# A change to a kernel

A Trainium2 kernel in raw Bass. Each change is traced through the code before it is run; then its result is given, and at the end why.

## The inputs

From the reference program:

~~~python
D_MODEL = 1024
BATCH = 1
SEQ = 512
DEPTH = 2
RET_HEADS = 4
RET_QK_DIM = D_MODEL // RET_HEADS
RET_V_DIM = 2 * RET_QK_DIM
RET_QK_W = RET_HEADS * RET_QK_DIM
RET_V_W = RET_HEADS * RET_V_DIM
RET_CHUNK = 128
ROPE_BASE = 10000.0
SB_HEADS = 16
SB_DIM = 64
SB_W = SB_HEADS * SB_DIM
SB_BLOCK = 128
D_FF = 4 * D_MODEL
N_MOD = 6
EPS = 1e-6
GN_EPS = 1e-5
IN_SPLITS = (RET_QK_W, RET_QK_W, RET_V_W, RET_V_W, SB_W, SB_W, SB_W, D_MODEL, D_MODEL)
IN_W = sum(IN_SPLITS)
kernel_name = "hybrid_retention_stickbreaking_gated_block"
_drawn_inputs = setup_inputs
def setup_inputs(seed: int = 0) -> dict:
    key = jax.random.key(seed)
    ks = jax.random.split(key, 16)
    f32 = jnp.float32
    def w(k, shape, fan_in):
        return jax.random.normal(k, shape, f32) * (fan_in ** -0.5)
    def gain(k, shape):
        return 1.0 + 0.02 * jax.random.normal(k, shape, f32)
    return {
        "x": jax.random.normal(ks[0], (BATCH, SEQ, D_MODEL), f32),
        "c": jax.random.normal(ks[1], (BATCH, D_MODEL), f32),
        "norm_mix_g": gain(ks[2], (DEPTH, D_MODEL)),
        "w_in": w(ks[3], (DEPTH, D_MODEL, IN_W), D_MODEL),
        "w_ret_out": w(ks[4], (DEPTH, RET_V_W, D_MODEL), RET_V_W),
        "w_sb_out": w(ks[5], (DEPTH, SB_W, D_MODEL), SB_W),
        "w_mix_out": w(ks[6], (DEPTH, D_MODEL, D_MODEL), D_MODEL),
        "norm_mlp_g": gain(ks[7], (DEPTH, D_MODEL)),
        "w_up": w(ks[8], (DEPTH, D_MODEL, D_FF), D_MODEL),
        "w_down": w(ks[9], (DEPTH, D_FF, D_MODEL), D_FF),
        "w_ada": w(ks[10], (DEPTH, D_MODEL, N_MOD * D_MODEL), D_MODEL),
        "b_ada": 0.02 * jax.random.normal(ks[11], (DEPTH, N_MOD * D_MODEL), f32),
        "final_g": gain(ks[12], (D_MODEL,)),
    }
def setup_inputs(seed=0):
    import zlib
    import numpy as np
    out = dict(_drawn_inputs(seed))
    spreads = {}
    factors = {'norm_mix_g': 3.283, 'norm_mlp_g': 2.876, 'final_g': 2.878}
    for name, (base, spread) in spreads.items():
        noise = np.random.default_rng([zlib.crc32(name.encode()), seed]).standard_normal(out[name].shape)
        drawn = base * np.exp(spread * noise) if base else spread * noise
        out[name] = __import__('jax').numpy.asarray(drawn.astype(out[name].dtype))
    for name, factor in factors.items():
        out[name] = (out[name] * factor).astype(out[name].dtype)
    return out
~~~

## The kernel

This version passes the check below. Parts that the changes do not touch are left out, as marked.

~~~python
import math
from contextlib import ExitStack
import numpy as np
import concourse.bass as bass
from concourse import mybir
P = 128
D = 1024
SEQ = 512
DEPTH = 2
KT = D // P
TB = SEQ // P
UNIT = 256
# ... lines 13 to 16 left out
D_FF = 4096
QUARTERS = D_FF // D
# ... lines 19 to 30 left out
MIX = SB_OUT + 4
MLP = MIX + 4
# ... lines 33 to 48 left out
OFF = [0, 512, 1024, 896]
WID = [SEQ - P * j for j in range(TB)]
# ... lines 51 to 53 left out
HALVES = (slice(0, HALF), slice(HALF, SEQ))
NORM_STEPS = 2 * KT
# ... lines 56 to 58 left out
RET_UNITS = 6
KH = KT // 2
WHOLE = slice(0, KT)
K_HALVES = (slice(0, KH), slice(KH, KT))
# ... lines 63 to 75 stand in the diff
    layer, at = divmod(2 * pair + unit, LAYER_UNITS)
    return layer * (LAYER_UNITS - SEVENS) + sum(not is_seven(n) for n in range(at))
def low_order(layer):
    order, pair = [], layer * LAYER_PAIRS
    for unit in range(LAYER_UNITS):
# ... lines 81 to 84 left out
class Chain:
    def __init__(self, eng, sem):
        self.eng, self.sem, self.base, self.count = eng, sem, 0, 0
    def mark(self, ins):
        ins.then_inc(self.sem, 1)
# ... lines 90 to 95 left out
def hybrid_trunk(nc, x, c, norm_mix_g, w_in, w_ret_out, w_sb_out, w_mix_out, norm_mlp_g,
# ... lines 97 to 102 left out
    with ctx:
        def sb(name, shape, dt=f32):
            return ctx.enter_context(nc.sbuf_tensor(name, shape, dt))
        def sem(name):
            return ctx.enter_context(nc.semaphore(name))
        x_T = sb("x_T", [P, KT, SEQ])
        h_hi = sb("h_hi", [P, KT, SEQ], f32r)
        h_lo = sb("h_lo", [P, KT, SEQ], f32r)
        y_base = nc.sbuf_base
        y_hi = sb("y_hi", [P, KT, SEQ], f32r)
        y_lo = sb("y_lo", [P, KT, SEQ], f32r)
# ... lines 114 to 132 left out
        wx_hi, wx_lo = (nc.alloc_sbuf_tensor_at(name, [P, 3, PAIRS, P], f32r, offset=ya_base + 4 * 3 * PAIRS * P * i)
# ... lines 134 to 143 left out
        before = sb("before", [P, P + 1])
# ... lines 145 to 205 left out
        def raw_block(s):
            return w_raw[:, s, :, :].rearrange("p k n -> p (k n)").rearrange("p (i q n) -> p q i n", i=PAIRS, q=4)
        A11, A21, A12, A22 = range(4)
        proj = ctx.enter_context(nc.psum_tensor("proj", [P, 2, SEQ], f32))
        att = ctx.enter_context(nc.psum_tensor("att", [P, 6, SEQ], f32))
# ... lines 211 to 214 left out
        def chain_bank(q):
            return att[:, q % 2, 0:HALF]
        FIRST_TILE, FIFTH = att[:, 2, :], att[:, 3, 0:HALF]
# ... lines 218 to 226 stand in the diff
            return att[:, 2 + g % 2, 0:HALF]
        def tail_late(j):
            return att[:, TAIL_BANKS[j], 0:HALF]
        def turned_out(t, half):
            return att[:, (2, 0)[t - 1] + half, :] if t in (1, 2) else proj[:, half, :]
# ... lines 232 to 268 left out
        x_normed, h_half, h_ready = sem("x_normed"), sem("h_half"), sem("h_ready")
# ... lines 270 to 282 left out
        u_ready, u_half, u_split = sem("u_ready"), sem("u_half"), sem("u_split")
# ... lines 284 to 286 left out
        h_summed, t_made, t_half, t_ready = sem("h_summed"), sem("t_made"), sem("t_half"), sem("t_ready")
        b12_copied, tu_made, tu_half, tu_ready = sem("b12_copied"), sem("tu_made"), sem("tu_half"), sem("tu_ready")
        x_added = sem("x_added")
        sums_made, seven_hi, seven_lo, sums_lo = (
            sem("sums_made"), sem("seven_hi"), sem("seven_lo"), sem("sums_lo"))
        made = [None] + [sem(f"made{n}") for n in range(1, 8)]
        first_copied, sixth_copied, fifth_copied = sem("first_copied"), sem("sixth_copied"), sem("fifth_copied")
        u_relued = sem("u_relued")
# ... lines 295 to 299 left out
        block = ctx.enter_context(nc.Block())
# ... lines 301 to 367 left out
        def _(pool):
# ... lines 369 to 388 left out
            def seven_low(layer, unit):
# ... lines 390 to 393 left out
                for k in range(0, KT, 2):
                    ins = pool.tensor_tensor(w_lo[:, 2 * s, k:k + 2, :], w_raw[:, s, k:k + 2, 0:P],
                                             w_hi[:, 2 * s, k:k + 2, :], ALU.subtract)
                ins.then_inc(seven_lo, 1)
                pool.wait_ge(seven_hi, 5 * q + 2)
                for i in range(0, PAIRS, 2):
                    ins = pool.tensor_tensor(wx_lo[:, 0, i:i + 2, :], second[:, i:i + 2, :],
                                             wx_hi[:, 0, i:i + 2, :], ALU.subtract)
                ins.then_inc(seven_lo, 1)
                pool.wait_ge(seven_hi, 5 * q + 3)
                for i in range(0, PAIRS, 2):
                    ins = pool.tensor_tensor(w_lo[:, 2 * s + 1, 2 * i:2 * i + 4:2, :], third[:, i:i + 2, :],
                                             w_hi[:, 2 * s + 1, 2 * i:2 * i + 4:2, :], ALU.subtract)
                ins.then_inc(seven_lo, 1)
                pool.wait_ge(seven_hi, 5 * q + 4)
                pool.wait_ge(sums_made, 4 * q + 4)
                for k in range(1, KT, 4):
                    ins = pool.tensor_tensor(w_lo[:, 2 * s + 1, k:k + 3:2, :], w_raw[:, s, k:k + 3:2, P:2 * P],
                                             w_hi[:, 2 * s + 1, k:k + 3:2, :], ALU.subtract)
                ins.then_inc(lo_ready, 4)
            for layer in range(DEPTH):
                for unit, j, ks in low_order(layer):
# ... lines 416 to 422 left out
                    for k in range(ks.start, ks.stop, 2):
                        ins = pool.tensor_tensor(w_lo[:, slot, k:k + 2, :], w_raw[:, s, k:k + 2, P * j:P * (j + 1)],
                                                 w_hi[:, slot, k:k + 2, :], ALU.subtract)
                    ins.then_inc(lo_ready, (ks.stop - ks.start) // KH)
        @block.scalar
        def _(act):
# ... lines 429 to 443 left out
            for k in range(KT):
                if k % 2:
                    act.wait_ge(x_turned, k + 1)
                    act.activation(x_T[:, k, :], att[:, k % 6, :], ACT.Copy).then_inc(x_ready, 1)
# ... lines 448 to 451 left out
            def split_weights(pair, unit, j, part_of=None):
                s = unit % 2
                if part_of != 1:
                    act.wait_ge(raw_in[s], 16 * (pair + unit // 2 + 1))
                ks = slice(0, KT) if part_of is None else slice(KT // 2 * part_of, KT // 2 * (part_of + 1))
                ins = act.activation(w_hi[:, 2 * s + j, ks, :], w_raw[:, s, ks, P * j:P * (j + 1)], ACT.Copy)
                if part_of != 0:
                    ins.then_inc(hi_ready, 2)
            def split_half(pair, unit, j, kh):
# ... lines 461 to 463 left out
                act.activation(w_hi[:, 2 * s + j, ks, :], w_raw[:, s, ks, P * j:P * (j + 1)],
                               ACT.Copy).then_inc(hi_ready, 1)
            def seven_split(layer, f, j, which):
                s, slot = j % 2, 2 * (j % 2)
                q = seven(layer, f, j)
                if which == 0:
                    act.wait_ge(raw_in[s], 16 * (layer * LAYER_PAIRS + 4 * f + (MLP + j) // 2 + 1))
                    ins = act.activation(w_hi[:, slot, :, :], w_raw[:, s, :, 0:P], ACT.Copy)
                elif which == 1:
                    act.wait_ge(sums_made, 4 * q + 2)
                    ins = act.activation(wx_hi[:, 0, :, :], raw_block(s)[:, A21, :, :], ACT.Copy)
                elif which == 2:
# ... lines 476 to 482 stand in the diff
            def products(pair, unit, j):
                act.wait_ge(proj_done, 2 * plain(pair, unit) + j + 1)
            def added(pair, unit, half):
# ... lines 486 to 491 left out
            def copy_rows(i):
                act.wait_ge(rows_done, i + 1)
                cols = P * FIRST_PIECES[i][2]
                act.activation(row_sum[:, i % 2, 0:cols], att[:, 4 + i % 2, 0:cols], ACT.Copy).then_inc(rows_copied, 1)
# ... lines 496 to 531 left out
            def high_half(n, g):
# ... lines 533 to 535 left out
                act.wait_ge(x_normed, NORM_STEPS * n + g + 1)
# ... lines 537 to 578 left out
            def copy_ada(layer, i, batch):
                act.wait_ge(ada_added, 6 * layer + 3 * i + batch + 1)
                act.activation(ada_rows[:, :], att[:, ADA_BANK, 0:UNIT], ACT.Copy).then_inc(ada_copied, 1)
            def sigmoid(dst, src):
                ins = act.activation(dst, src, ACT.Sigmoid)
                act.preload_act_table_set(EXP_LN)
                return ins
            for layer in range(DEPTH):
# ... lines 587 to 689 left out
                def head_pair_out(n, tile):
                    act.wait_ge(sb_done, n + 1)
                    act.activation(y_hi[:, tile, :], att[:, SB_OUT_BANK:SB_OUT_BANK + 1, :], ACT.Copy).then_inc(sb_half, 1)
# ... lines 693 to 704 left out
                def group(pair, g, at, last):
                    n = 8 * layer + 2 * g
                    logs(n)
                    for half in range(2):
                        act.wait_ge(gate_used, 8 * layer + 2 * g + half + 1)
                        products(pair, at, half)
                        act.activation(gate_t, proj[:, half, :], ACT.Sigmoid).then_inc(bank_free[half], 1)
# ... lines 712 to 730 left out
                    if last:
                        products(pair, at + 2, 0)
                        act.activation(sg[:, 2, :], proj[:, 0, :], ACT.Sigmoid).then_inc(bank_free[0], 1)
                        split_weights(pair, at + 4, 0)
                        products(pair, at + 2, 1)
                        act.activation(sg[:, 3, :], proj[:, 1, :], ACT.Sigmoid).then_inc(bank_free[1], 1)
# ... lines 737 to 757 left out
                for m in range(4):
                    for half in range(2):
                        act.wait_ge(merged_sum, KT * layer + 2 * m + half + 1)
                        act.activation(h_hi[:, 2 * m + half, :], merged_t[:, half, :], ACT.Copy).then_inc(merged_half, 1)
# ... lines 762 to 769 left out
                def split_t(which):
                    act.wait_ge(t_made, 4 * layer + which + 1)
                    act.activation(t_hi[:, which, :, :], t_sum[:, which, :, :], ACT.Copy).then_inc(t_half, 1)
                def split_tu(f, which):
                    n = (QUARTERS - 1) * layer + f
                    act.wait_ge(tu_made, 4 * PAIRS * n + 4 * (PAIRS - 1) + which + 1)
                    act.activation(tu_hi[which], tu_sum[which], ACT.Copy).then_inc(tu_half, 1)
                def high_u(f, k):
                    act.wait_ge(u_ready, KT * (4 * layer + f) + k + 1)
                    if k % 2 == 0 and f < QUARTERS - 1:
                        act.activation(tu_sum[T3][:, k // 2, :], u_bank(0)[:, HALF:SEQ], ACT.Copy).then_inc(b12_copied, 1)
                    act.activation(y_hi[:, k, :], u_bank(k), ACT.Copy).then_inc(u_half, 1)
                def relu_second(q):
                    act.wait_ge(made[4], q + 1)
                    act.wait_ge(joined_22, q + 1)
# ... lines 785 to 791 stand in the diff
                        elif which in (0, 4):
                            split_weights(pair, MLP + j + 1, which // 4)
# ... lines 794 to 800 stand in the diff
                    act.wait_ge(made[1], q + 1)
                    if q > 0:
                        act.wait_ge(joined_11, q)
                    act.activation(relu_t[:, 0, 0:HALF], chain_bank(q), ACT.Copy).then_inc(first_copied, 1)
                    act.wait_ge(made[5], q + 1)
                    if q > 0:
                        act.wait_ge(joined_22, q)
                    act.activation(fifth, FIFTH, ACT.Copy).then_inc(fifth_copied, 1)
                    ahead(1)
                    ahead(2)
                    if after_up:
                        relu_second(q - 1)
                    elif after_seven:
                        act.wait_ge(made[4], q)
                    ahead(4)
                    act.wait_ge(made[6], q + 1)
                    if q > 0:
                        act.wait_ge(joined_12, q)
                    act.activation(relu_t[:, 0, HALF:SEQ], chain_bank(q), ACT.Copy).then_inc(sixth_copied, 1)
                    if after_up:
                        high_u(f, 2 * j - 1)
                    act.wait_ge(made[3], q + 1)
                    ahead(3)
                    if up:
                        act.wait_ge(joined_11, q + 1)
                        act.wait_ge(joined_12, q + 1)
# ... lines 827 to 833 stand in the diff
                            k = 2 * m + half
# ... lines 835 to 862 stand in the diff
                    split_tu(f, T2)
                    seven_split(layer, f, DOWN + 1, 3)
                    split_tu(f, T3)
                    split_tu(f, T4)
                    for d in (1, 2, 3):
                        seven_unit(pair, f, DOWN + d)
                def last_down(pair, f):
                    q = seven(layer, f, DOWN - 1)
                    high_u(f, KT - 2)
                    act.wait_ge(made[7], q + 1)
                    split_weights(pair, MLP + DOWN + 1, 0)
# ... lines 874 to 899 left out
        def _(pe):
# ... lines 901 to 940 left out
            def first_products(ks, js=(0, 1)):
                for j in js:
# ... lines 943 to 945 left out
                    for k in ks:
                        if j == js[0]:
                            pe.wait_ge(h_ready, 2 * (k + 1))
# ... lines 949 to 1154 left out
            for layer in range(DEPTH):
# ... lines 1156 to 1274 left out
                for m in range(6):
                    hi, lo, unit = (y_hi, y_lo, SB_OUT + m) if m < 4 else (h_hi, h_lo, SB_OUT + m)
                    tile_ready = {0: lambda k: pe.wait_ge(sb_ready, 8 * layer + k + 2),
                                  4: lambda k: pe.wait_ge(merged_ready, KT * layer + k + 1)}.get(m)
# ... lines 1279 to 1281 left out
                def half_product(n, w, at, rows, bank, begins, ends):
# ... lines 1283 to 1286 left out
                    last.then_inc(made[n], 1)
# ... lines 1288 to 1298 left out
                def tile_read(f, j, tile):
                    if j < DOWN:
                        pe.wait_ge(u_ready, KT * (4 * layer + f) + 2 * j + tile + 1)
                    else:
                        pe.wait_ge(x_added, 2 * (DOWN_SEVENS * layer + DOWN_RANK[8 * f + j]) + tile + 1)
# ... lines 1304 to 1310 stand in the diff
                    wait_t(f, j, T4)
                    pe.wait_ge(lo_ready, 8 * pair + 4 * (MLP + j) + 4 + LO_CREDIT)
                    pe.wait_ge(joined_22, q + 1)
                    half_product(4, wide, in_slot(2 * s + 1, 1), t_block(j < DOWN, T4), chain_bank(q), False, True)
# ... lines 1315 to 1339 stand in the diff
                    pe.wait_ge(first_copied, q + 1)
                    half_product(6, wx, in_extra(1), t_block(up, T2), chain_bank(q), False, False)
                    pe.wait_ge(fifth_copied, q + 1)
# ... lines 1343 to 1351 stand in the diff
                    pe.wait_ge(sixth_copied, q + 1)
                    pe.wait_ge(seven_lo, 3 * q + 3)
                    half_product(7, wide, in_slot(2 * s + 1, 0), t_block(up, T3), chain_bank(q), False, False)
                def quarter(pair, f):
# ... lines 1356 to 1365 stand in the diff
                            continue
                        for half in range(2):
# ... lines 1368 to 1374 stand in the diff
                if layer < DEPTH - 1:
                    tail_units(2 * layer + 2, first + 4 * (QUARTERS - 1), MLP + 6, y_hi, y_lo, at_layer)
                else:
                    final_unit(first + 4 * (QUARTERS - 1), MLP + 7, y_hi, y_lo, at_layer)
            n = 2 * DEPTH
            for k in range(KT):
                if k == KT // 2:
                    final_mean_square(1, at_layer)
                for t in (2, 3):
                    if t == 3 and k % 4 == 0:
                        pe.wait_ge(*((y_stored_dve, 1) if k == 0 else (y_stored, 1)))
                    if k >= 6:
                        pe.wait_ge(x_normed, NORM_STEPS * n + k + 3)
# ... lines 1388 to 1391 left out
        def _(dve):
# ... lines 1393 to 1424 left out
            def weigh_rows(acc, raw, done):
                own.link(dve.tensor_scalar(acc, raw[:, 0, :], c_act[:, 0:1], None, ALU.mult))
                for k in range(1, KT):
                    ins = dve.scalar_tensor_tensor(acc, raw[:, k, :], c_act[:, k:k + 1], acc, ALU.mult, ALU.add)
                    if k < KT - 1:
                        own.link(ins)
                    else:
                        ins.then_inc(done, 1)
# ... lines 1433 to 1439 left out
            def take_first(i):
# ... lines 1441 to 1443 left out
                if which == 0:
                    ins = dve.tensor_tensor(n_shift[:, cols], att[:, 1, cols], mod[:, cols], ALU.add)
                else:
                    scale = slice(KT + tile, KT + tile + n)
                    own.link(dve.scalar_tensor_tensor(mod[:, scale], att[:, 1, scale], 1.0, mod[:, scale], ALU.add, ALU.add))
                    ins = dve.tensor_tensor(n_scale[:, cols], mod[:, scale], vecs[:, 1, cols], ALU.mult)
                ins.then_inc(first_taken, 1)
                dve.wait_ge(first_taken, i + 1)
            def first_scale(k):
                if k == 0:
                    dve.wait_ge(rstd_ready, 2)
                if k >= 2:
                    dve.wait_ge(h_ready, 2 * (k - 1))
                dve.scalar_tensor_tensor(att[:, 2 + k % 2, :], x_T[:, k, :], n_scale[:, k:k + 1], att[:, 0, :],
                                         ALU.mult, ALU.mult).then_inc(x_normed, 2)
            def first_low(k):
                dve.wait_ge(h_half, 2 * (k + 1))
                dve.scalar_tensor_tensor(h_lo[:, k, :], att[:, 2 + k % 2, :], n_shift[:, k:k + 1], h_hi[:, k, :],
                                         ALU.add, ALU.subtract).then_inc(h_ready, 2)
            def first_rooted(k):
                dve.tensor_tensor(x_rooted[:, k - 4, :], x_T[:, k, :], att[:, 0, :], ALU.mult).then_inc(x_normed, 2)
            def first_whole(k):
                if k >= 6:
                    dve.wait_ge(h_ready, 2 * (k - 1))
# ... lines 1468 to 1502 left out
            def take_ada(layer, i, batch):
# ... lines 1504 to 1508 left out
                ins = dve.tensor_tensor(cols, cols, turned, ALU.add)
                ins.then_inc(ada_taken, 1)
                dve.wait_ge(ada_taken, 6 * layer + 3 * i + batch + 1)
            def products(pair, unit, half):
                dve.wait_ge(proj_done, 2 * plain(pair, unit) + half + 1)
# ... lines 1514 to 1547 left out
            def add_part(n, k, t, pair, unit, gate_col):
# ... lines 1549 to 1554 left out
                ins = dve.scalar_tensor_tensor(x, proj[:, j, HALVES[0]] if m == 0 else tail_late(j), gate, x,
# ... lines 1556 to 1621 left out
            for layer in range(DEPTH):
                first = layer * LAYER_PAIRS
                dve.sem_inc(ada_summed, ADA_CREDIT)
                for i in range(RET_LOOPS):
                    pair = first + RET_PAIRS * i
                    for h in range(2):
# ... lines 1628 to 1664 left out
                        for n, j in enumerate((0, 1, 3, 2)):
                            dve.wait_ge(probs_half, 4 * head + n + 1)
                            ins = dve.tensor_tensor(p_lo[:, OFF[j]:OFF[j] + WID[j]], p_ret[:, OFF[j]:OFF[j] + WID[j]],
# ... lines 1668 to 1727 left out
                def log_weights(n, a):
# ... lines 1729 to 1733 left out
                    dve.tensor_tensor(logits[:, a, :], scores_of(a), logits[:, a, :],
                                      ALU.subtract).then_inc(logits_ready, 1)
# ... lines 1736 to 1738 left out
                def low_output(n, tile):
                    dve.wait_ge(sb_half, n + 1)
                    dve.tensor_tensor(y_lo[:, tile, :], att[:, SB_OUT_BANK:SB_OUT_BANK + 1, :], y_hi[:, tile, :],
                                      ALU.subtract).then_inc(sb_ready, 1)
# ... lines 1743 to 1792 left out
                for m in range(6):
                    for half in range(2):
                        k = 2 * (m % 4) + half
                        if m < 4:
# ... lines 1797 to 1802 left out
                            dve.tensor_tensor(h_lo[:, k, :], merged_t[:, half, :], h_hi[:, k, :],
                                              ALU.subtract).then_inc(merged_ready, 1)
# ... lines 1805 to 1808 left out
                def sum_h(i):
                    dve.tensor_tensor(h_sum[:, 2 * i:2 * i + 2, :], h_hi[:, 2 * i:2 * i + 2, :], h_lo[:, 2 * i:2 * i + 2, :],
                                      ALU.add).then_inc(h_summed, 1)
                def sum_t(which):
                    b11, b12, b21, b22 = (h_sum[:, odd:KT:2, HALVES[tokens]] for odd in range(2) for tokens in range(2))
                    t = [t_sum[:, n, :, :] for n in range(4)]
                    if which == T1:
                        dve.wait_ge(h_summed, PAIRS * (layer + 1))
                    elif which in (T2, T4):
                        dve.wait_ge(t_made, 4 * layer + which)
                    b, a = ((b12, b11), (b22, t[T1]), (b22, b12), (b21, t[T2]))[which]
                    dve.tensor_tensor(t[which], b, a, ALU.subtract).then_inc(t_made, 1)
                def low_t(which):
                    dve.wait_ge(t_half, 4 * layer + which + 1)
                    dve.tensor_tensor(t_lo[:, which, :, :], t_sum[:, which, :, :], t_hi[:, which, :, :],
                                      ALU.subtract).then_inc(t_ready, 1)
                def sum_weights_13(f, j):
                    q, s, block = seven(layer, f, j), j % 2, raw_block(j % 2)
                    dve.wait_ge(raw_in[s], 16 * (first + 4 * f + (MLP + j) // 2 + 1))
                    if q > 0:
                        dve.wait_ge(seven_lo, 3 * q)
                    dve.tensor_tensor(third, block[:, A11, :, :], block[:, A21, :, :], ALU.subtract).then_inc(sums_made, 1)
                    dve.tensor_tensor(block[:, A21, :, :], block[:, A21, :, :], block[:, A22, :, :],
                                      ALU.add).then_inc(sums_made, 1)
# ... lines 1833 to 1846 stand in the diff
                    dve.tensor_tensor(y_lo[:, k, :], u_bank(k), y_hi[:, k, :], ALU.subtract).then_inc(u_split, 1)
                def sum_tu(f, i, which, u):
                    n = 4 * PAIRS * ((QUARTERS - 1) * layer + f) + 4 * i
                    t = [t[:, i, :] for t in tu_sum]
                    early, late = HALVES
                    if which == T1:
                        a, b = t[T3], u[:, early]
                    elif which == T2:
                        dve.wait_ge(tu_made, n + 1)
                        a, b = u[:, late], t[T1]
                    elif which == T3:
                        a, b = u[:, late], t[T3]
                    else:
                        dve.wait_ge(tu_made, n + 2)
                        a, b = u[:, early], t[T2]
                    dve.tensor_tensor(t[which], a, b, ALU.subtract).then_inc(tu_made, 1)
                def low_tu(f, which):
                    n = (QUARTERS - 1) * layer + f
                    dve.wait_ge(tu_half, 4 * n + which + 1)
                    if which == T2:
# ... lines 1867 to 1877 stand in the diff
                    dve.wait_ge(fifth_copied, q + 1)
                    dve.tensor_tensor(att[:, q % 2, HALF:SEQ], fifth, chain_bank(q), ALU.add).then_inc(joined_22, 1)
                def first_of_u(f, m):
                    low_u(f, 2 * m)
                    if f < QUARTERS - 1:
                        dve.wait_ge(b12_copied, PAIRS * ((QUARTERS - 1) * layer + f) + m + 1)
                        sum_tu(f, m, T1, u_bank(0))
                def second_of_u(f, m):
                    low_u(f, 2 * m + 1)
                    if f < QUARTERS - 1:
                        for which in (T2, T3, T4):
                            sum_tu(f, m, which, u_bank(1))
                def add_tile(f, j, tile):
                    q, k = seven(layer, f, j), 2 * (j - DOWN) + tile
                    bank = att[:, q % 2, :] if tile else FIRST_TILE
                    if tile:
                        dve.wait_ge(made[4], q + 1)
# ... lines 1895 to 1897 left out
                        dve.wait_ge(joined_12, q + 1)
                    dve.scalar_tensor_tensor(x_T[:, k, :], bank, mod[:, ds(gates + KT * GATE2 + k, 1)],
                                             x_T[:, k, :], ALU.mult, ALU.add).then_inc(x_added, 1)
# ... lines 1901 to 1914 stand in the diff
                        sum_weights_24(nf, nj)
                    if after_up:
                        first_of_u(*before)
                        square_second(*before)
                        second_of_u(*before)
                    elif after_down:
# ... lines 1921 to 1930 stand in the diff
                                      ALU.add).then_inc(joined_11, 1)
                    dve.wait_ge(made[3], q + 1)
                    dve.wait_ge(sixth_copied, q + 1)
                    dve.tensor_tensor(FIRST_TILE[:, HALF:SEQ], relu_t[:, 0, HALF:SEQ], FIFTH,
# ... lines 1935 to 1972 stand in the diff
                    low_tu(f, T3)
                    seven_unit(f, DOWN + 1)
                    for half in range(2):
                        add_to_x(pair, MLP + DOWN, half, half, gates + KT * GATE2)
                    seven_unit(f, DOWN + 2)
                    seven_unit(f, DOWN + 3)
                def last_down(pair, f):
                    square_first(f, 3)
                    join_22(seven(layer, f, 3))
                    first_of_u(f, 3)
# ... lines 1983 to 2005 left out
    half = RET_QK // 2
# ... lines 2007 to 2029 left out
~~~

## The check

Each version is built for the chip and then run in the instruction-level simulator with its race detector on. The run must end, and the outputs must be finite and agree with the reference within bounds. A version can fail by a data race, a semaphore race, a deadlock, NaN or inf, wrong values, a read of memory that it has not written, or a refusal by the build. The simulator fills memory that was never written with NaN and refuses most reads of bytes that still belong to an earlier tile.

## Change 1, to the kernel above

~~~diff
--- before.py
+++ after.py
@@ -63,13 +63,16 @@
 PAIRS = KT // 2
 T1, T2, T3, T4 = range(4)
 DOWN = 4
-SEVEN_UNITS = ([8 * f + m for f in range(1, QUARTERS) for m in range(DOWN)]
+SEVEN_UNITS = ([DOWN - 1] + [8 * f + m for f in range(1, QUARTERS) for m in range(DOWN)]
                + [8 * f + DOWN + d for f in range(QUARTERS - 1) for d in (1, 2, 3)])
 SEVEN_RANK = {unit: rank for rank, unit in enumerate(sorted(SEVEN_UNITS))}
 DOWN_RANK = {unit: rank for rank, unit in enumerate(sorted(u for u in SEVEN_UNITS if u % 8 >= DOWN))}
 SEVENS, DOWN_SEVENS = len(SEVEN_RANK), len(DOWN_RANK)
 def is_seven(unit):
     return unit - MLP in SEVEN_RANK
+UP_RANK = {unit: rank for rank, unit in enumerate(sorted(u for u in SEVEN_UNITS if u % 8 < DOWN))}
+def up_seven(layer, f, m):
+    return len(UP_RANK) * layer + UP_RANK[8 * f + m]
 def seven(layer, f, j):
     return SEVENS * layer + SEVEN_RANK[8 * f + j]
 def plain(pair, unit):
@@ -218,9 +221,9 @@
         def u_bank(k):
             return att[:, 4 + k % 2, :]
         def first_u(k):
-            return att[:, (4, 0, 2, 0)[k // 2] + k % 2, :]
-        def sums_24(j):
-            return (proj[:, :, :] if 1 <= j < DOWN else att[:, 4:6, :]).rearrange("p a (i n) -> p a i n", i=PAIRS)
+            return att[:, (4, 0, 4)[k // 2] + k % 2, :]
+        def sums_24(f, j):
+            return (att[:, 2:4, :] if f == 0 and j < DOWN else proj[:, :, :] if 1 <= j < DOWN else att[:, 4:6, :]).rearrange("p a (i n) -> p a i n", i=PAIRS)
         def rstd_of(t):
             return att[:, t, 0:HALF]
         def scaled(g):
@@ -476,7 +479,7 @@
                     ins = act.activation(w_hi[:, slot + 1, 0:KT:2, :], third, ACT.Copy)
                 elif which == 3:
                     act.wait_ge(sums_made, 4 * q + 4)
-                    ins = act.activation(wx_hi[:, 1:3, :, :], sums_24(j), ACT.Copy)
+                    ins = act.activation(wx_hi[:, 1:3, :, :], sums_24(f, j), ACT.Copy)
                 else:
                     ins = act.activation(w_hi[:, slot + 1, 1:KT:2, :], w_raw[:, s, 1:KT:2, P:2 * P], ACT.Copy)
                 ins.then_inc(seven_hi, 1)
@@ -785,7 +788,8 @@
                     act.activation(relu_t[:, 1, :], att[:, q % 2, :], ACT.Relu).then_inc(u_relued, 1)
                 def seven_unit(pair, f, j):
                     q, up = seven(layer, f, j), j < DOWN
-                    after_up, after_seven = 1 <= j < DOWN, j != DOWN + 1
+                    after_seven = is_seven(MLP + 8 * f + j - 1)
+                    after_up = after_seven and 1 <= j < DOWN
                     def ahead(which):
                         if is_seven(MLP + 8 * f + j + 1):
                             seven_split(layer, f + (j + 1) // 8, (j + 1) % 8, which)
@@ -794,7 +798,7 @@
                     if after_seven:
                         act.wait_ge(made[7], q)
                     else:
-                        products(pair, MLP + DOWN, 1)
+                        products(pair, MLP + j - 1, 1)
                     ahead(0)
                     if after_up:
                         high_u(f, 2 * j - 2)
@@ -827,7 +831,7 @@
                         act.activation(relu_t[:, 0, :], FIRST_TILE, ACT.Relu).then_inc(u_relued, 1)
                 def up(pair, f):
                     for m in range(DOWN):
-                        if f > 0:
+                        if is_seven(MLP + 8 * f + m):
                             seven_unit(pair, f, m)
                             continue
                         for half in range(2):
@@ -835,28 +839,33 @@
                             products(pair, MLP + m, half)
                             act.activation(relu_t[:, half, :], proj[:, half, :], ACT.Relu).then_inc(bank_free[half], 1)
                             act.wait_ge(bank_free[half], plain(pair, MLP + m) + 2)
-                            if k == 6:
-                                act.wait_ge(tu_made, 4 * (PAIRS * (QUARTERS - 1) * layer + 2))
+                            if k == 4:
+                                act.wait_ge(tu_made, 4 * (PAIRS * (QUARTERS - 1) * layer + 1))
                             act.activation(first_u(k), relu_t[:, half, :], ACT.Square).then_inc(u_ready, 1)
                             act.wait_ge(u_ready, KT * 4 * layer + k + 1)
                             if half == 0:
                                 act.activation(tu_sum[T3][:, m, :], first_u(k)[:, HALF:SEQ], ACT.Copy).then_inc(b12_copied, 1)
                             act.activation(y_hi[:, k, :], first_u(k), ACT.Copy).then_inc(u_half, 1)
-                            if m < 3:
-                                split_weights(pair, MLP + m + 2, half)
-                            if m >= 2:
-                                split_t(2 * (m - 2) + half)
+                            if m == 0:
+                                split_weights(pair, MLP + 2, half)
+                            elif k == 3:
+                                seven_split(layer, 0, 3, 0)
+                                split_t(T1)
+                                split_t(T2)
+                                split_t(T3)
+                                split_t(T4)
+                            elif k == 4:
+                                for which in (1, 2, 4):
+                                    seven_split(layer, 0, 3, which)
+                            elif k == 5:
+                                seven_split(layer, 0, 3, 3)
                 def down(pair, f):
                     q = seven(layer, f, DOWN + 1)
-                    if f > 0:
-                        high_u(f, KT - 2)
-                        act.wait_ge(made[7], q)
-                        seven_split(layer, f, DOWN + 1, 0)
-                        relu_second(q - 1)
-                        high_u(f, KT - 1)
-                    else:
-                        seven_split(layer, f, DOWN + 1, 0)
-                        act.wait_ge(t_made, 4 * (layer + 1))
+                    high_u(f, KT - 2)
+                    act.wait_ge(made[7], q)
+                    seven_split(layer, f, DOWN + 1, 0)
+                    relu_second(q - 1)
+                    high_u(f, KT - 1)
                     for which in (1, 2, 4):
                         seven_split(layer, f, DOWN + 1, which)
                     split_tu(f, T1)
@@ -1304,7 +1313,7 @@
                 def wait_t(f, j, which):
                     if j == DOWN + 1:
                         pe.wait_ge(tu_ready, 4 * ((QUARTERS - 1) * layer + f) + which + 1)
-                    elif f == 1 and j == 0:
+                    elif f == 0 and j == DOWN - 1:
                         pe.wait_ge(t_ready, 4 * layer + which + 1)
                 def fourth(pair, f, j):
                     q, s = seven(layer, f, j), j % 2
@@ -1315,25 +1324,26 @@
                 def seven_unit(pair, f, j):
                     q, s, up = seven(layer, f, j), j % 2, j < DOWN
                     pe.wait_ge(seven_lo, 3 * q + 1)
-                    if j == DOWN + 1 and f == 0:
-                        pe.wait_ge(tu_made, 4 * (PAIRS * (QUARTERS - 1) * layer + PAIRS))
-                    if j >= 2 and j != DOWN + 1 and j != DOWN + 2:
+                    if f == 0 and j == DOWN - 1:
+                        pe.wait_ge(tu_made, 4 * (PAIRS * (QUARTERS - 1) * layer + 2))
+                    elif j in (0, 1):
+                        tile_read(f - 1, DOWN + 2 + j, 1)
+                    elif j == DOWN + 1 or j == DOWN + 2:
+                        if f > 0 or j == DOWN + 2:
+                            tile_read(f, j - 3, 1)
+                    else:
                         tile_read(f, j - 2, 1)
-                    elif j == 0:
-                        tile_read(f - 1, DOWN + 2, 1)
-                    elif j == 1:
-                        tile_read(f - 1, DOWN + 3, 1)
-                    elif f > 0:
-                        tile_read(f, j - 3, 1)
                     half_product(1, wide, in_slot(2 * s, 0), block_of(up, 0, 0), chain_bank(q), True, False)
                     wait_t(f, j, T1)
                     pe.wait_ge(seven_lo, 3 * q + 2)
                     if q > 0:
                         pe.wait_ge(joined_12, q)
+                    if f == 0 and j == DOWN - 1:
+                        pe.wait_ge(sums_lo, q + 1)
                     half_product(5, wx, in_extra(0), t_block(up, T1), FIFTH, True, False)
                     if j == 0:
                         fourth(pair - 4, f - 1, DOWN + 3)
-                    elif j != DOWN + 1:
+                    elif is_seven(MLP + 8 * f + j - 1):
                         fourth(pair, f, j - 1)
                     wait_t(f, j, T2)
                     pe.wait_ge(sums_lo, q + 1)
@@ -1343,9 +1353,9 @@
                     half_product(3, wx, in_extra(2), block_of(up, 1, 1), FIFTH, False, True)
                     if j == 0:
                         tile_read(f - 1, DOWN + 3, 0)
-                    elif j != DOWN + 1:
+                    elif is_seven(MLP + 8 * f + j - 1):
                         tile_read(f, j - 1, 0)
-                    elif f > 0:
+                    elif j == DOWN + 1:
                         tile_read(f, DOWN - 1, 0)
                     half_product(2, wide, in_slot(2 * s, 1), block_of(up, 1, 0), FIRST_TILE[:, 0:HALF], True, True)
                     wait_t(f, j, T3)
@@ -1356,10 +1366,10 @@
                     for m in range(DOWN):
                         if m == f == 0:
                             normed_unit(2 * layer + 1, pair, MLP, at_mlp)
-                        elif f == 0:
+                        elif is_seven(MLP + 8 * f + m):
+                            seven_unit(pair, f, m)
+                        else:
                             whole_unit(pair, MLP + m, h_hi, h_lo)
-                        else:
-                            seven_unit(pair, f, m)
                     for m in range(4 if f < QUARTERS - 1 else 2 if layer < DEPTH - 1 else 3):
                         if is_seven(MLP + 8 * f + DOWN + m):
                             seven_unit(pair, f, DOWN + m)
@@ -1368,7 +1378,7 @@
                             begins = m == half == 0
                             half_unit(pair, MLP + DOWN + m, half, y_hi, y_lo,
                                       (lambda k: pe.wait_ge(u_split, KT * (4 * layer + f) + k + 1)) if begins else None,
-                                      (lambda: fourth(pair, f, DOWN - 1)) if begins and f > 0 else None, 2)
+                                      (lambda: fourth(pair, f, DOWN - 1)) if begins else None, 2)
                 for f in range(QUARTERS - 1):
                     quarter(first + 4 * f, f)
                 quarter(first + 4 * (QUARTERS - 1), QUARTERS - 1)
@@ -1833,14 +1843,14 @@
                 def sum_weights_24(f, j):
                     q, block = seven(layer, f, j), raw_block(j % 2)
                     dve.wait_ge(sums_made, 4 * q + 2)
-                    dve.tensor_tensor(sums_24(j)[:, 0, :, :], block[:, A21, :, :], block[:, A11, :, :],
+                    dve.tensor_tensor(sums_24(f, j)[:, 0, :, :], block[:, A21, :, :], block[:, A11, :, :],
                                       ALU.subtract).then_inc(sums_made, 1)
                     dve.wait_ge(sums_made, 4 * q + 3)
-                    dve.tensor_tensor(sums_24(j)[:, 1, :, :], block[:, A12, :, :], sums_24(j)[:, 0, :, :],
+                    dve.tensor_tensor(sums_24(f, j)[:, 1, :, :], block[:, A12, :, :], sums_24(f, j)[:, 0, :, :],
                                       ALU.subtract).then_inc(sums_made, 1)
                 def low_sums(f, j):
                     dve.wait_ge(seven_hi, 5 * seven(layer, f, j) + 5)
-                    dve.tensor_tensor(wx_lo[:, 1:3, :, :], sums_24(j), wx_hi[:, 1:3, :, :],
+                    dve.tensor_tensor(wx_lo[:, 1:3, :, :], sums_24(f, j), wx_hi[:, 1:3, :, :],
                                       ALU.subtract).then_inc(sums_lo, 1)
                 def low_u(f, k):
                     dve.wait_ge(u_half, KT * (4 * layer + f) + k + 1)
@@ -1867,11 +1877,11 @@
                         dve.wait_ge(tu_made, 4 * PAIRS * (n + 1))
                     dve.tensor_tensor(tu_lo[which], tu_sum[which], tu_hi[which], ALU.subtract).then_inc(tu_ready, 1)
                 def square_first(f, m):
-                    dve.wait_ge(u_relued, 2 * (4 * ((QUARTERS - 1) * layer + f - 1) + m) + 1)
+                    dve.wait_ge(u_relued, 2 * up_seven(layer, f, m) + 1)
                     dve.tensor_tensor(u_bank(0), relu_t[:, 0, :], FIRST_TILE, ALU.mult).then_inc(u_ready, 1)
                 def square_second(f, m):
                     q = seven(layer, f, m)
-                    dve.wait_ge(u_relued, 2 * (4 * ((QUARTERS - 1) * layer + f - 1) + m) + 2)
+                    dve.wait_ge(u_relued, 2 * up_seven(layer, f, m) + 2)
                     dve.tensor_tensor(u_bank(1), relu_t[:, 1, :], att[:, q % 2, :], ALU.mult).then_inc(u_ready, 1)
                 def join_22(q):
                     dve.wait_ge(made[7], q + 1)
@@ -1901,14 +1911,15 @@
                 def seven_unit(f, j):
                     q = seven(layer, f, j)
                     nf, nj = f + (j + 1) // 8, (j + 1) % 8
-                    before_seven, after_up = is_seven(MLP + 8 * nf + nj), 1 <= j < DOWN
+                    before_seven, after_seven = is_seven(MLP + 8 * nf + nj), is_seven(MLP + 8 * f + j - 1)
                     before = (f, j - 1) if j > 0 else (f - 1, 7)
-                    after_down = not after_up and j != DOWN + 1
+                    after_up = after_seven and 1 <= j < DOWN
+                    after_down = after_seven and not after_up
                     if after_up:
                         square_first(*before)
                     elif after_down:
                         add_tile(*before, 0)
-                    if j != DOWN + 1:
+                    if after_seven:
                         join_22(q - 1)
                     if before_seven:
                         sum_weights_13(nf, nj)
@@ -1921,10 +1932,6 @@
                         add_tile(*before, 1)
                     if j == DOWN + 1:
                         low_tu(f, T4)
-                    if f == 0 and j >= DOWN + 2:
-                        low_t(j - DOWN - 1)
-                    elif f == 1 and j == 0:
-                        low_t(T4)
                     dve.wait_ge(made[2], q + 1)
                     dve.wait_ge(first_copied, q + 1)
                     dve.tensor_tensor(FIRST_TILE[:, 0:HALF], relu_t[:, 0, 0:HALF], FIRST_TILE[:, 0:HALF],
@@ -1935,38 +1942,53 @@
                                       ALU.add).then_inc(joined_12, 1)
                     if before_seven:
                         low_sums(nf, nj)
+                def first_pairs(*pairs):
+                    for i in pairs:
+                        dve.wait_ge(b12_copied, PAIRS * (QUARTERS - 1) * layer + i + 1)
+                        for which in range(4):
+                            sum_tu(0, i, which, first_u(2 * i + (which > T1)))
+                def first_low_u(k):
+                    dve.wait_ge(u_half, KT * 4 * layer + k + 1)
+                    dve.tensor_tensor(y_lo[:, k, :], first_u(k), y_hi[:, k, :], ALU.subtract).then_inc(u_split, 1)
+                def first_up():
+                    dve.wait_ge(h_ready, NORM_STEPS * (2 * layer + 2))
+                    for i in range(PAIRS):
+                        sum_h(i)
+                    first_low_u(0)
+                    sum_t(T1)
+                    first_low_u(1)
+                    sum_t(T2)
+                    sum_t(T3)
+                    first_low_u(2)
+                    sum_t(T4)
+                    first_pairs(0)
+                    sum_weights_13(0, 3)
+                    first_low_u(3)
+                    first_pairs(1)
+                    sum_weights_24(0, 3)
+                    low_t(T1)
+                    low_t(T2)
+                    first_low_u(4)
+                    low_sums(0, 3)
+                    low_t(T3)
+                    first_low_u(5)
+                    first_pairs(2)
+                    low_t(T4)
+                    seven_unit(0, 3)
                 def up(f):
-                    for m in range(DOWN):
-                        if f > 0:
+                    if f == 0:
+                        first_up()
+                    else:
+                        for m in range(DOWN):
                             seven_unit(f, m)
-                            continue
-                        for half in range(2):
-                            k = 2 * m + half
-                            if m == 1:
-                                sum_h(2 * half)
-                                sum_h(2 * half + 1)
-                            elif m == 2:
-                                sum_t(2 * half)
-                                sum_t(2 * half + 1)
-                            elif k == KT - 1:
-                                sum_weights_13(0, DOWN + 1)
-                                low_t(T1)
-                                sum_weights_24(0, DOWN + 1)
-                            dve.wait_ge(u_half, KT * 4 * layer + k + 1)
-                            dve.tensor_tensor(y_lo[:, k, :], first_u(k), y_hi[:, k, :], ALU.subtract).then_inc(u_split, 1)
-                            for i in {5: (0, 1), 6: (2,), 7: (3,)}.get(k, ()):
-                                dve.wait_ge(b12_copied, PAIRS * (QUARTERS - 1) * layer + i + 1)
-                                for which in range(4):
-                                    sum_tu(0, i, which, first_u(2 * i + (which > T1)))
                 def down(pair, f):
-                    if f > 0:
-                        square_first(f, 3)
-                        join_22(seven(layer, f, 3))
-                        sum_weights_13(f, DOWN + 1)
-                        first_of_u(f, 3)
-                        square_second(f, 3)
-                        second_of_u(f, 3)
-                        sum_weights_24(f, DOWN + 1)
+                    square_first(f, 3)
+                    join_22(seven(layer, f, 3))
+                    sum_weights_13(f, DOWN + 1)
+                    first_of_u(f, 3)
+                    square_second(f, 3)
+                    second_of_u(f, 3)
+                    sum_weights_24(f, DOWN + 1)
                     low_tu(f, T1)
                     low_tu(f, T2)
                     low_sums(f, DOWN + 1)
~~~

### Trace

1. The diff, hunk by hunk.
- `SEVEN_UNITS` gains `DOWN - 1` = 3, so unit 3 of quarter 0 becomes a seven-product unit. `UP_RANK` and `up_seven` are new.
- `first_u` maps k//2 = 0, 1, 2 to banks 4, 0, 4 of `att`. `sums_24(f, j)` uses `att[:, 2:4, :]` for f == 0, j < 4.
- Scalar: `seven_split`, `seven_unit` (`after_seven`, `after_up`, `products(..., j - 1, 1)`), `up`, and `down` without its f == 0 branch.
- PE: `wait_t`, `seven_unit` waits, `fourth` conditions, `quarter`.
- Vector: `sum_weights_24`, `low_sums`, `square_*`, `seven_unit`, `first_pairs`, `first_low_u`, `first_up`, `up`, `down`.

2. Ranks. Before, up sevens were f = 1..3, m = 0..3 (12) and down sevens f = 0..2, d = 1..3 (9), 21 in all. Now there are 22 per layer. Sorted: 3, 5, 6, 7, 8, 9 and so on, so `seven(0,0,3)` = 0, `seven(0,0,5)` = 1, `seven(0,1,0)` = 4. `UP_RANK` is 3→0, 8→1, ..., 13 per layer. `LAYER_UNITS - SEVENS` falls by one, and `plain` is computed from it. Is parity used with `plain` anywhere? `bank_free[half]` counts one per half per plain unit, so counts stay uniform.

3. `LO_CREDIT` and `low_order` for Pool. `low_order` walks units and its body is left out. `seven_low` adds `lo_ready` by 4, and a plain unit's two slots by 2 each, also 4. `fourth` waits `8 * pair + 4 * (MLP + j) + 4 + LO_CREDIT`, a formula unchanged by the kind of unit. `hi_ready` is incremented by 2 per slot for plain units only; its readers are left out.

4. Scalar, f = 0. m = 0: k = 0, 1, with `split_weights(pair, MLP + 2, 0)` and then half 1. Unit MLP+1 was split earlier, in lines not printed. m = 1: k = 2 does nothing; k = 3 does `seven_split(0)` for unit 3 and `split_t` T1 to T4. Unit 3 has s = 1 and slots 2, 3. Unit 1 (s = 1) occupied these. After `products(pair, MLP+1, 1)` unit 1 is done, so slots 2 and 3 are free. `w_hi[:, 2]` is written there. Previously this was split at m = 1, half 0 and half 1: the same freedom.

5. m = 2: k = 4 waits `tu_made` >= 4*(12*layer + 1), so pair 0 is done with banks 4, 5 before they are rewritten. Does it also cover `first_low_u(0)` and `(1)` reading banks 4 and 5? Vector issues both before `first_pairs(0)`, and its queue is in order, so `tu_made` = 4 follows them. Scalar's own reads of bank 4 into y_hi precede in order, and the Vector reads wait `u_half`. For k = 5, `first_u(5)` is bank 5, covered by the same count: T2, T3, T4 of pair 0 read `first_u(1)`.

6. Cycle test. Vector: `first_low_u(2)` waits `u_half` 3, given at k = 2. `sum_t(T1..T4)` needs `h_summed`, its own. `first_pairs(0)` waits `b12_copied` 1. `sum_weights_13(0,3)` waits `raw_in[1]`; q = 0 in layer 0. Scalar at k = 3 follows `u_half` 4 with `seven_split` 0 and `split_t`, which wait `t_made` 1..4, all made before Vector's `first_low_u(3)`. `first_low_u(3)` waits `u_half` 4. Then k = 4: `tu_made` 4 is available. Then `which` 1, 2, 4 need `sums_made` 2. At k = 5, `which` 3 needs `sums_made` 4, made by `sum_weights_24(0, 3)` before `first_low_u(4)`. `low_t(T1)` waits `t_half` 1. `low_sums(0,3)` waits `seven_hi` 5, after Scalar's k = 5 split, which needs the products of unit 2 half 1. PE for unit 2 needs `h_hi`, `h_lo` and weights, and the `proj` halves that Scalar's Relu frees at k = 2 and 3. No cycle.

7. `seven_hi` order. Splits are issued 0, then 1, 2, 4, then 3. Pool waits `5*q + 2`, `+3`, `+4`, as in `ahead(0), ahead(1), ahead(2), ahead(4), ahead(3)`. Same order. Pool's last step also waits `sums_made` 4*q+4.

8. Raw buffer. `sum_weights_13` overwrites `block[:, A21]` in place, which lies in the first half of the columns (or k range) of `w_raw`. Does `seven_split` 0, reading `w_raw[:, s, :, 0:P]`, race with it? `raw_block` flattens (k n) of 8*256 into (i q n): i = 4, q = 4, n = 128. A11 is k even, n 0:128; A21 is k even, n 128:256; A12 is k odd, n 0:128; A22 is k odd, n 128:256. So A21 is outside columns 0:P. Closed.

9. `sums_24(0, 3)` in banks 2 and 3. Who else uses them in quarter 0? `first_u` no longer does (k = 4, 5 use 4, 5). In the norm, Vector's scaled/x_normed use `att[:, 2 + g % 2, 0:HALF]`, finished by `h_ready` waited at `first_up`. Unit 0's products are proj. Vector writes `sums_24` after `first_pairs(1)`. FIRST_TILE (bank 2) and FIFTH (bank 3) are then written by PE in unit 3: product 5 waits `sums_lo` >= q + 1, so `low_sums` and, via `seven_hi` 5, the Scalar read are done. Does product 1, on `chain_bank(0)` bank 0, collide? It waits `tu_made` >= 8, pair 1 done, which covers banks 0 and 1 for `first_u(2)` and `first_u(3)`; Vector's y_lo reads precede.

10. `chain_bank(q)` in layer 1: q = `seven(1,0,3)` = 22, even, so bank 0. Unit 5 has q = 1, bank 1; unit 8 q = 4. Before, q was 0 at unit 5 and 3 at unit 8. Does parity against other bank uses matter at the layer's end? With 21 per layer, layer 1 began at odd q; both parities were used, so tail code handles banks 0 and 1. Now the last up seven (27) has rank 21, bank 1, in both layers. Before it was rank 20 for layer 0 (bank 0) and 41 for layer 1 (bank 1). Layer 0's tail thus changes parity. `tail_late` uses TAIL_BANKS, whose value is left out. `last_down` on Scalar waits `made[7]` and relu_second uses `q % 2`. The tail's protective waits are not printed.

11. `u_ready` counts: Scalar adds k = 0..5 (6), Vector adds the seven unit's two by `square_first(0,3)` and `square_second(0,3)` in `down`. 8 per quarter. The increments by two engines are ordered: `square_first` waits `u_relued`, which Scalar raises after k = 5. `high_u(0, 6)` waits `u_ready` 7; `b12_copied` gets its fourth count there.

12. `up_seven(0,0,3)` = 0, so `u_relued` 1 and 2. For (0,1,0) it is 1, giving 3, 4. Layer 1 starts at 13. Scalar increments twice per up seven. Matches.

13. Vector `seven_unit(0, 3)`: `after_seven` = is_seven(MLP+2) false; `before_seven` = is_seven(MLP+4) false. No joins. Then made[2], `first_copied`, join_11, and so on. Scalar `seven_unit(pair, 0, 3)`: is it reached in `up`? Yes; `products(pair, MLP+2, 1)`, then made[1]. Its `ahead` for unit 4, plain: `which` 0 and 4 call `split_weights(pair, MLP+4, 0/1)`. Unit 4 uses slots 0, 1 of unit 2, freed by the products wait. For j = 0 the test is_seven(MLP+8f-1) is unit 7 of f - 1: seven. For j = 5 unit 4 is plain. Same as before.

14. Scalar's `if q > 0: joined_11 >= q` guards relu_t[:, 0] in later units. For layer 1, unit 3 (q = 22), joined_11 >= 22 from layer 0: met. But plain relus write relu_t at k = 0..5 on Scalar itself: Vector reads of relu_t by `square_second` in the previous layer ended before. In unit 3, relu_t[:, 0, 0:HALF] is overwritten after its own Square read at k = 4; `act.wait_ge(u_ready, ...)` after the Square completes that read. Closed.

15. `fifth` buffer and t storage. `t_sum`, `t_hi`, `t_lo`, `h_sum` locations are left out. Now `sum_h` is done before `first_low_u(0)`, and t splits happen at m = 1. Which buffers do they alias? `wx_hi`/`wx_lo` sit at `ya_base`. Formerly `wx` was first written at unit 4 and `t_sum` from m = 2. If these overlay something only freed by merged products, they are all earlier than `normed_unit` work; `h_ready` at the full count orders after mix output. `tu_sum` T3 is written at k = 0 in both versions. Does `tu_sum` alias `h_sum` or `t_sum`? Formerly `sum_t` at m = 2 lived alongside tu_sum T3 columns 0, 1; `sum_tu` for T1, T2, T4 began at k = 5 after `sum_t`. Now `first_pairs(0)` follows `sum_t(T4)`, but `split_t` reads `t_sum` and `low_t` reads it after `first_pairs(1)`. Formerly `low_t(T1)` came at k = 7 and T2..T4 during units 6 to 8, with tu live, so there is no alias with `t_sum`.

16. `t_hi` and `t_lo` lifetimes: `tu` was live with t already. In quarter 0 unit 3 PE waits `t_ready` 4*layer + which + 1; Vector `low_t(T4)` precedes `seven_unit(0,3)`. `low_t` T1..T3 precede too. Layer 1 rewriting `t_sum` comes after all layer 0 reads.

17. PE in quarter 0: `whole_unit` for 1, 2, `seven_unit(pair,0,3)`. Product 5 waits FIFTH; `fourth` skipped since unit 2 plain. Unit 4's `half_unit` reads y with `u_split` counts 1..8 and `fourth(pair, 0, 3)` before the tail k. `u_split` 7 needs `low_u(0,6)` after `square_first`, needing `relu` of FIRST_TILE after joined_11/12, made by products 1, 2, 3, 5 and 6. `fourth` waits `joined_22` 1, from made[7]. `high_u(0,7)` needs `made[4]`. The callback ordering matches f > 0.

18. Unit 5 of f = 0: wait at product 1 skips tile_read since f = 0. chain_bank(1) is bank 1; prior use was `first_u(3)`, covered by `tu_made` 8 in unit 3. FIRST_TILE for q = 1: `tile_read(0, 3, 0)` waits `u_ready` 7, after `square_first` read it. FIFTH: `joined_12 >= q` = 1 and `made` order. `sums_24(0,5)` uses banks 4, 5 after `second_of_u(0,3)`; Vector's waits on `tu_made` and `sums_made` cover its own reads of them, and Scalar's reads are before by `u_half` waits in `low_u`.

19. `u_bank(0)` write by `square_first(0,3)` to bank 4: old content is `first_u(4)`, whose Vector readers (`first_low_u(4)`, T1 of `first_pairs(2)`) are covered by Vector's `tu_made` wait for T2 of pair 2, and Scalar's copy is before `u_relued`. Bank conflicts with Scalar closed by `u_relued`.

20. Scalar `down` at f = 0: `made[7] >= q` with q = 1, `relu_second(0)`. Matches. `low_tu(f, T2)` waits `tu_made` full; 16 per n: 12 from `first_pairs`, 4 from `first_of_u`/`second_of_u`.

21. Layer 1, product 1: bank 0 formerly used by attention and layer tail; `tu_made` 56 orders it. `sum_weights_13` waits `seven_lo >= 3*q`, covering `third`, but do PE reads of `wx_hi` from layer 0 precede the new split? They end long before. `wx` shares the `ya_base` region, used by retention or attention outputs in layer 1, finished before the MLP norm.

22. Weighing. The order, counts and banks printed all close. The riskiest new access is `sums_24(0, 3)` in banks 2 and 3 against PE's FIFTH product, closed by `pe.wait_ge(sums_lo, q + 1)`. The unseen part is the layer 0 tail parity and the Pool order. The forecast is a pass.

Verdict before the run: it passes the check (chance of passing: 69 in 100).

### Result

The version passed the check.

## Why change 1 passed

A near version failed with a data race:

~~~text
RaceCondition: Single-core race (core 0)
READ(h_lo) without proper synchronization with prior op WRITE(h_lo) which is DVE instruction #674, but this READ is only synchronized with DVE instructions through #673.
[cut]
~~~

From that version to this one:

~~~diff
--- before.py
+++ after.py
@@ -1952,4 +1952,5 @@
                     dve.tensor_tensor(y_lo[:, k, :], first_u(k), y_hi[:, k, :], ALU.subtract).then_inc(u_split, 1)
                 def first_up():
+                    dve.wait_ge(h_ready, NORM_STEPS * (2 * layer + 2))
                     for i in range(PAIRS):
                         sum_h(i)
~~~

The weak place is the new start of `first_up`. `sum_h(i)` reads `h_hi` and `h_lo` with no other wait before it, and Vector itself writes `h_lo` in the norm just before. The deciding rule is in the Trainium skill's VectorE page: the DRAIN does not make a same-engine read-after-write safe, and a semaphore does. The line `dve.wait_ge(h_ready, NORM_STEPS * (2 * layer + 2))` supplies it: 16 * 2 = 32 in layer 0 and 16 * 4 = 64 in layer 1, the full count of the layer's second norm.

The near version lacks exactly this line. Its message says that a READ of `h_lo` is synchronized with DVE only through #673, while #674 wrote it. The reader is likely `sum_h(3)`, over tiles 6 and 7, and #674 the last `h_lo` write but one; the message names no reader.

The kernel before the change had no such wait. There `sum_h` stood at m == 1, behind the waits on `u_half` for k = 0 and 1. `u_half` follows unit 0's products, which need all of `h_lo`; the PE waits inside `normed_unit` are left out. Moving the sums ahead of those waits removed that indirect order.

On a chip. No chip run of this version is shown, and a pass in the simulator leaves that open.

The trace in hindsight. The forecast was right. One phrase is false: step 8 first places `block[:, A21]` in the first half of the columns, but A21 is k even, columns 128:256. The same step works this out, so its conclusion stands. Steps 9 and 15 come nearest to the deciding line: both cite `h_ready`, but for banks 2 and 3 and for reuse of buffers. No step asks whether Vector's own last `h_lo` write is complete before `sum_h` reads it. Step 10 rests on left-out lines: the old last up ranks 20 and 41 used bank 0 in layer 0 and bank 1 in layer 1, so "tail code handles banks 0 and 1" does not show layer 0's tail safe on bank 1. Steps 3 and 15 also rest partly on unseen bodies and addresses, and step 21 on the unseen address of `ya_base`. The pass settles these doubts for the simulator.

To carry over. When a Vector read of data that Vector wrote is moved ahead of waits on other engines, check that a semaphore wait still covers the last of those writes, since queue order alone does not.
